# A change to a kernel

A Trainium2 kernel in raw Bass. Each change is traced through the code before it is run; then its result is given, and at the end why.

## The inputs

From the reference program:

~~~python
D_MODEL = 1024
BATCH = 1
SEQ = 512
DEPTH = 2
N_BRANCHES = 4
BRANCH_WIDTH = D_MODEL // 4
HEAD_DIM = 64
N_HEADS = BRANCH_WIDTH // HEAD_DIM
HGRN_CHUNK = 64
IDX_HEADS = 8
IDX_DIM = 32
TOPK_MAX = 256
Q_BLOCK = 128
ROPE_THETA = 10000.0
RWKV_W_LORA = 32
RWKV_A_LORA = 32
RWKV_V_LORA = 32
RWKV_G_LORA = 64
RWKV_COLS = 3 * BRANCH_WIDTH + RWKV_W_LORA + RWKV_A_LORA + RWKV_G_LORA
D_FF = 4 * D_MODEL
NORM_EPS = 1e-6
RWKV_GN_EPS = 64e-5
MASK_VALUE = -1e30
COL_SIZES = (
    BRANCH_WIDTH, BRANCH_WIDTH, BRANCH_WIDTH, BRANCH_WIDTH,
    BRANCH_WIDTH, BRANCH_WIDTH, BRANCH_WIDTH,
    IDX_HEADS * IDX_DIM, IDX_DIM, IDX_HEADS,
    RWKV_COLS,
    BRANCH_WIDTH, BRANCH_WIDTH, BRANCH_WIDTH, N_HEADS,
    N_BRANCHES * D_MODEL,
)
IN_COLS = sum(COL_SIZES)
kernel_name = 'hybrid_gated_hgrn2_dsa_rwkv7_fox'
F32 = jnp.float32
_drawn_inputs = setup_inputs
def setup_inputs(seed: int = 0) -> dict:
    key = jax.random.key(seed)
    ks = jax.random.split(key, 32)
    W = BRANCH_WIDTH
    def nrm(k, shape, scale):
        return scale * jax.random.normal(k, shape, F32)
    def gain(k, n):
        return 1.0 + nrm(k, (DEPTH, n), 0.02)
    return {
        'x': nrm(ks[0], (BATCH, SEQ, D_MODEL), 1.0),
        'norm_mix_pre': gain(ks[1], D_MODEL),
        'norm_mix_post': gain(ks[2], D_MODEL),
        'norm_mlp_pre': gain(ks[3], D_MODEL),
        'norm_mlp_post': gain(ks[4], D_MODEL),
        'w_in': nrm(ks[5], (DEPTH, D_MODEL, IN_COLS), D_MODEL ** -0.5),
        'w_branch': nrm(ks[6], (DEPTH, N_BRANCHES, W, D_MODEL), W ** -0.5),
        'w_out': nrm(ks[7], (DEPTH, D_MODEL, D_MODEL), D_MODEL ** -0.5),
        'hgrn_lb_logits': nrm(ks[8], (DEPTH, W), 1.0),
        'hgrn_norm_w': gain(ks[9], HEAD_DIM),
        'fox_f_bias': 2.0 + nrm(ks[10], (DEPTH, N_HEADS), 0.5),
        'rwkv_mu': jax.random.uniform(ks[11], (DEPTH, RWKV_COLS), F32),
        'rwkv_w0': -3.0 + nrm(ks[12], (DEPTH, W), 1.0),
        'rwkv_w2': nrm(ks[13], (DEPTH, RWKV_W_LORA, W), 0.5 * RWKV_W_LORA ** -0.5),
        'rwkv_a0': nrm(ks[14], (DEPTH, W), 0.5),
        'rwkv_a2': nrm(ks[15], (DEPTH, RWKV_A_LORA, W), RWKV_A_LORA ** -0.5),
        'rwkv_g2': nrm(ks[16], (DEPTH, RWKV_G_LORA, W), RWKV_G_LORA ** -0.5),
        'rwkv_k_k': 0.85 + nrm(ks[17], (DEPTH, W), 0.05),
        'rwkv_k_a': 1.0 + nrm(ks[18], (DEPTH, W), 0.05),
        'rwkv_r_k': nrm(ks[19], (DEPTH, N_HEADS, HEAD_DIM), 0.1),
        'rwkv_ln_w': gain(ks[20], W),
        'rwkv_ln_b': nrm(ks[21], (DEPTH, W), 0.02),
        'rwkv_v0': nrm(ks[22], (DEPTH - 1, W), 0.5),
        'rwkv_v1': nrm(ks[23], (DEPTH - 1, W, RWKV_V_LORA), W ** -0.5),
        'rwkv_v2': nrm(ks[24], (DEPTH - 1, RWKV_V_LORA, W), RWKV_V_LORA ** -0.5),
        'w_up': nrm(ks[25], (DEPTH, D_MODEL, D_FF), D_MODEL ** -0.5),
        'w_down': nrm(ks[26], (DEPTH, D_FF, D_MODEL), D_FF ** -0.5),
    }
def setup_inputs(seed=0):
    import zlib
    import numpy as np
    out = dict(_drawn_inputs(seed))
    spreads = {}
    factors = {'norm_mlp_pre': 2.72,
     'norm_mlp_post': 2.907,
     'hgrn_norm_w': 13.517,
     'rwkv_ln_w': 19.107,
     'rwkv_ln_b': 18.539,
     'norm_mix_post': 2.749,
     'fox_f_bias': 5.521,
     'rwkv_r_k': 4.058}
    for name, (base, spread) in spreads.items():
        noise = np.random.default_rng([zlib.crc32(name.encode()), seed]).standard_normal(out[name].shape)
        drawn = base * np.exp(spread * noise) if base else spread * noise
        out[name] = jnp.asarray(drawn.astype(out[name].dtype))
    for name, factor in factors.items():
        out[name] = (out[name] * factor).astype(out[name].dtype)
    return out
~~~

## The kernel

This version passes the check below. Parts that the changes do not touch are left out, as marked.

~~~python
import numpy as np
import concourse.bass as bass
from concourse import mybir
from contextlib import ExitStack
LAYERS, T, D = 2, 512, 1024
P = 128
KT = D // P
W = D // 4
HD = 64
H = W // HD
NT = T // P
FT = W // P
IH, IDIM, TOPK = 8, 32, min(256, T // 4)
# ... lines 14 to 40 left out
DENSE = [(name, i) + UNIT[name] for name, i0, i1 in ORDER for i in range(i0, i1)]
MLP0 = len(DENSE)
BANK0 = -MLP0 % 4
INDEX = {(n, i): k for k, (n, i, _, _) in enumerate(DENSE)}
# ... lines 45 to 68 left out
SLOT = [slot_of(c) for c in range(CHUNKS)]
# ... lines 70 to 74 left out
assert all(SLOT[CHUNK_OF[INDEX[(n, 0)]]] < SLOTS - 1 for n in ("ai", "bv", "dv"))
BEFORE = [max((b for b in range(c) if SLOT[b] == SLOT[c]), default=None) for c in range(CHUNKS)]
OUT0 = CHUNK_OF[INDEX[("out", 0)]]
# ... lines 78 to 83 left out
def schedule():
    reach, taken, gated = {}, {}, {}
    at = 0
    def place(key, steps, limit):
        nonlocal at
        at = max(at, min(at + steps, END[INDEX[limit]]))
        reach[key], taken[key], gated[key] = at, at - TAKE_LAG, at - GATE_LAG
    def all_of(key, last):
        nonlocal at
        end = END[INDEX[last]]
        at = max(at, end)
# ... lines 95 to 97 left out
    for lv in range(8):
        place(("a_level", lv), FILL["a_level"][lv], ("cl", 0))
    for c in range(NT + 1):
        place(("a_keys", c), FILL["a_keys"], ("cl", 0))
    for c in range(NT):
        place(("a_chunk", c), FILL["a_chunk"], ("cl", 0))
    for i in range(2):
        place(("a_norm", i), FILL["a_norm"], ("cl", 0))
    all_of("B", ("bv", 1))
    for r in range(7):
        place(("b_rope", r), FILL["b_rope"][r], ("branch0", KT - 1))
    for i in range(3 * IH):
        place(("b_ix", i), FILL["b_ix"], ("branch0", KT - 1))
    for r in range(TOPK // 8):
        place(("b_topk", r), FILL["b_topk"][r // 8] + 2 * (r == TOPK // 8 - 1), ("gate1", 3))
    taken[("b_topk", TOPK // 8 - 1)] = at
    held = at
    for i in range(16):
        for n in range(2):
            place(("b_att", i, n), FILL["b_att"][n][i % 2], ("gate1", 3))
            taken[("b_att", i, n)] = held
    all_of("C", ("gate1", 3))
    place("c_start", FILL["c_start"], ("gate2", 2))
    for i in range(2):
        place(("c_prep", i), FILL["c_prep"][i], ("gate2", 2))
    for g in range(NT // 2):
        for n in range(2):
            place(("c_mask", g, n), FILL["c_mask"][n], ("gate2", 2))
        for lv in range(1, 7):
            for n in range(2):
                place(("c_level", g, lv, n), FILL["c_level"][n], ("gate2", 2))
        for c in (2 * g, 2 * g + 1):
            for i in range(4 - c % 2):
                place(("c_out", c, i), FILL["c_out"][c % 2][i], ("gate2", 2))
    for i in range(2):
        place(("c_norm", i), FILL["c_norm"], ("dv", 1))
    all_of("D", ("gate2", 3))
    for i in range(4):
        place(("d_prep", i), FILL["d_prep"][i], ("gate3", 3))
    taken[("d_prep", 3)] = at
    held = at
    for i in range(16):
        for n in range(2):
            place(("d_att", i, n), FILL["d_att"][n], ("gate3", 3))
            taken[("d_att", i, n)] = held
    all_of("branches", ("branch3", KT - 1))
# ... lines 144 to 150 stand in the diff
PC, _n = {}, 0
for name, n in (("pre", 8), ("post", 8), ("mpre", 8), ("mpost", 8), ("hgw", 1), ("lb0", 2), ("lb1", 2),
                ("foxb", 1), ("mu", 7), ("w0", 2), ("a0", 2), ("kk", 2), ("ka", 2), ("rk", 2), ("lnw", 2),
                ("lnb", 2), ("v0", 2), ("flag", 1)):
    PC[name] = _n
# ... lines 156 to 159 left out
for name, n in (("ones", P), ("eps", 1), ("ident", P), ("blk", P), ("roth", P), ("roti", P), ("rep", P), ("reprot", P),
# ... lines 161 to 165 left out
LEVELS = [2 ** i for i in range(7)]
NM = len(LEVELS) * P + (len(LEVELS) - 1) * HD
def constants():
    c = np.zeros((P, NCON), np.float32)
    i, j = np.arange(P)[:, None], np.arange(P)[None, :]
    put = lambda name, v: c.__setitem__((slice(None), slice(CC[name], CC[name] + v.shape[1])), v)
    put("ident", (i == j) * 1.0)
    put("ones", np.ones((P, P)))
    put("blk", (i // HD == j // HD) * 1.0)
    def rot(dim):
        half, r = dim // 2, j % dim
        return np.where((r < half) & (i == j + half), -1.0, 0.0) + np.where((r >= half) & (i == j - half), 1.0, 0.0)
# ... lines 178 to 191 left out
    m, low = np.zeros((P, len(LEVELS), P), np.float32), np.zeros((P, len(LEVELS) - 1, HD), np.float32)
    for k, n in enumerate(LEVELS):
# ... lines 194 to 208 left out
    def at(self, layer, k):
        return self.handle, layer * self.per_layer + k
    def up(self, times=1):
        self.count += times
        return self.handle, 1
def trunk_kernel(nc, x_in, wproj, wmerge, wrest, par_in, con_in, mask_in, rope_in, out):
# ... lines 215 to 217 left out
    MUL, ADD, SUB = ALU.mult, ALU.add, ALU.subtract
    ctx = ExitStack()
    with ctx:
# ... lines 221 to 230 left out
        def signal(name, per_layer):
            signals.append(Signal(ctx.enter_context(nc.semaphore(name)), name, per_layer))
            return signals[-1]
        x = sb("x", [P, KT, T])
        hn = [sb(f"hn_{n}", [P, KT, T], f32r) for n in ("hi", "lo")]
        y0 = nc.sbuf_base
        y = [sb(f"y_{n}", [P, 2, FT, T], f32r) for n in ("hi", "lo")]
# ... lines 238 to 248 left out
        slab = sb("slab", [P, 20, FT * T])
        assert nc.sbuf_base == slab0 + 20 * FT * T * 4
        wx = [nc.alloc_sbuf_tensor_at(f"wx_{n}", [P, 2, CH], dt, offset=slab0 + i * FT * T * 4)
              for n, dt, i in (("hi", f32r, 4), ("lo", f32r, 6), ("raw", f32, 6))]
        wy = [nc.alloc_sbuf_tensor_at(f"wy_{n}", [P, 2, CH], dt, offset=y0 + i * 2 * FT * T * 4)
              for n, dt, i in (("hi", f32r, 0), ("lo", f32r, 1), ("raw", f32, 1))]
# ... lines 255 to 258 left out
        cum = [nc.alloc_sbuf_tensor_at(f"cum_{n}", [P, T], f32r, offset=slab0 + (4 * FT + i) * T * 4) for i, n in enumerate(("hi", "lo"))]
        xsq = mix
        u = [nc.alloc_sbuf_tensor_at(f"u_{n}", [P, KT, T], f32r, offset=slab0 + (8 + 4 * i) * FT * T * 4)
             for i, n in enumerate(("hi", "lo"))]
# ... lines 263 to 277 left out
        ps = [ctx.enter_context(nc.psum_tensor(f"bank{i}", [P, 512], f32)) for i in range(8)]
        def S(i, half=None):
            v = slab[:, i, :].rearrange("p (t n) -> p t n", t=FT)
            return v if half is None else v[:, half, :]
        def C(name, lo=0, hi=P, n=P):
            return con[lo:hi, CC[name]:CC[name] + n]
        def pcol(name, i=0, lo=0, hi=P):
            return par[lo:hi, PC[name] + i:PC[name] + i + 1]
        def gain_col(name, m):
            return npre[:, m:m + 1] if name == "npre" else pcol(name, m)
        def heads(ap):
            return ap.rearrange("p (h t) -> p h t", t=P)
        def over_heads(ap):
            return ap[:, None, :].to_broadcast([P, H, P])
        def over_pair(ap):
            return ap[:, None, :].to_broadcast([P, 2 * H, P])
        def halves(ap, n, half):
# ... lines 295 to 303 stand in the diff
            m = len(LEVELS) * P + k * HD
            return msk[:, m:m + HD]
        def eyes(n):
            return C("eye2", n=HD)[:, None, :].to_broadcast([P, n, HD])
        def half(i):
            return slab[:, i // 2, (i % 2) * T:(i % 2 + 1) * T]
        c_lt = [half(24), rstd[:, :]]
        c_halves = [half(25), half(26), half(27), half(28), y_f[:, 0, :], half(31)]
        c_turned = half(29)
# ... lines 313 to 364 left out
        a_ln = signal("a_log_gate_ready", 1)
        a_sig = signal("a_sigmoids_ready", 4)
        a_diff = signal("a_decay_exponents_ready", 7)
        a_exp = signal("a_decays_ready", 7)
        a_ops = signal("a_level_operands_ready", 8)
# ... lines 370 to 377 stand in the diff
        a_o_used = signal("a_outputs_taken", NT)
        a_su = signal("a_state_update_ready", NT)
        a_st = signal("a_state_ready", NT + 1)
        a_sq = signal("a_squared", 2)
        a_ss = signal("a_sum_ready", 2)
# ... lines 383 to 390 left out
        b_rope = signal("b_rope_done", 7)
        b_ix = signal("b_index_scores_ready", IH * 3)
# ... lines 393 to 463 left out
        def _(sp):
# ... lines 465 to 487 left out
            for layer in layers():
                def rows(src, per_layer, at, n=1):
                    return src[layer * per_layer + at:layer * per_layer + at + n]
                for c in range(SLOTS + EXTRA, MLP_CHUNK0):
# ... lines 492 to 497 left out
                    elif name == "out":
# ... lines 499 to 503 left out
                        if i == 3:
                            sp.wait_ge(*dense_done.at(layer, INDEX[("branch3", KT - 1)] + 1))
# ... lines 506 to 531 left out
        def _(pe):
# ... lines 533 to 535 left out
            for L in layers():
# ... lines 537 to 559 left out
                def dense(place_):
                    for s_ in range(step[0], REACH[place_]):
# ... lines 562 to 571 left out
                        if kind == "tm":
                            tt = 2 * i + k // 4
                            pair = SLOT[c - i]
# ... lines 575 to 586 left out
                def enter():
                    for n in range(2):
                        for pair in (1 - n, n):
                            if n == 0 and (L or pair == 0):
                                pe.wait_ge(*w_split.at(L, 4 - 2 * pair))
                            for k in range(KT):
# ... lines 593 to 597 left out
                                if pair == 1 - n:
                                    pe.wait_ge(*h_ready.at(L, n * KT + k + 1))
                                for d in (2 * pair, 2 * pair + 1):
# ... lines 601 to 603 left out
                                if (n, pair, k) == (0, 1, 2) and L:
                                    last_half(L - 1)
                                if (n, pair, k) == (1, 1, 3):
                                    pe.wait_ge(*entry_added.at(L, 1))
                                    mm(ps[5][:, :], C("ones"), xsq[:, 0, :]).then_inc(*sumsq.up())
# ... lines 609 to 615 left out
                def half_sum(b, n, first, last, *terms):
                    for k, term in enumerate(terms):
                        ins = mm(ps[b][:, HALF[n]], C("ones"), term[:, HALF[n]], start=first and k == 0, stop=last and k == len(terms) - 1)
                    if last:
                        ins.then_inc(*sumsq.up())
                def attention(which, q, k, v, pt):
                    base = 16 * which
                    def logits(p):
# ... lines 624 to 628 left out
                        for side in range(2):
                            lo = side * HD
                            ins = mm(ps[4 + side][:, 0:n], q[lo:lo + HD, t, b * P:(b + 1) * P], k[lo:lo + HD, t, 0:n],
# ... lines 632 to 637 left out
                    def transposed(i):
# ... lines 639 to 641 left out
                        for j in range(i // H + 1):
                            ins = pe.transpose(ps[6][:, j * P:(j + 1) * P], S(6 + i % 4 // 2, i % 2)[:, j * P:(j + 1) * P],
                                               C("ident"))
# ... lines 645 to 659 left out
                    dense(("d_prep", 2) if which else ("b_topk", TOPK // 8 - 3))
                    logits(1)
                    dense(("d_prep", 3) if which else ("b_topk", TOPK // 8 - 1))
# ... lines 663 to 680 left out
                def lora_out(i_, b):
                    lo = i_ // FT * 32
                    t = i_ % FT
                    mm(ps[b][:, :], lora[lo:lo + 32, t * P:(t + 1) * P], S(15, 0)[lo:lo + 32, :], start=True, stop=True)\
# ... lines 685 to 689 left out
                for tt in range(NT):
                    ins = pe.transpose(ps[7][:, tt * P:(tt + 1) * P], rstd[:, tt * P:(tt + 1) * P], C("ident"))
                ins.then_inc(*rstd_tr.up())
                dense("A")
                pe.wait_ge(*rstd_col.at(L, 1))
                pe.wait_ge(*dve_took.at(L, TAKEN_BY["dve"][INDEX[("aq", 1)]]))
                k_ = S(1)
# ... lines 697 to 731 stand in the diff
                for c in range(NT):
                    pe.wait_ge(*a_st.at(L, c + 1))
                    pe.wait_ge(*a_tr_used.at(L, c + 1))
                    if c:
                        pe.wait_ge(*a_o_used.at(L, c))
                    for t in range(FT):
                        for lo in (0, HD):
                            mm(ps[5][lo:lo + HD, t * P:(t + 1) * P], st[lo:lo + HD, t, :], S(6)[lo:lo + HD, t, c * P:(c + 1) * P],
# ... lines 740 to 746 stand in the diff
                        lo, t = (h % 2) * HD, h // 2
                        ins = mm(ps[6][lo:lo + HD, t * HD:(t + 1) * HD], kh_[:, c, h * HD:(h + 1) * HD],
                                 v_[:, c, h * HD:(h + 1) * HD], start=True, stop=True)
                    ins.then_inc(*a_su.up())
                    dense(("a_chunk", c))
                dense(("a_norm", 0))
                pe.wait_ge(*a_sq.at(L, 2))
                for t in range(FT):
                    mm(ps[4 + t][:, :], C("blk"), S(19, t), start=True, stop=True).then_inc(*a_ss.up())
                dense(("a_norm", 1))
                dense("B")
                pe.wait_ge(*a_var.at(L, 1))
                pe.wait_ge(*act_took.at(L, TAKEN_BY["act"][INDEX[("bs", 0)]]))
                for tt in range(NT):
                    ins = pe.transpose(ps[7][:, tt * P:(tt + 1) * P], small[:, tt * P:(tt + 1) * P], C("ident"))
                ins.then_inc(*b_iwt.up())
                for r, (src, t, con_name) in enumerate(((8, 0, "roth"), (8, 1, "roth"), (9, 0, "roth"), (9, 1, "roth"),
                                                        (11, 0, "roti"), (11, 1, "roti"))):
                    if r >= 2:
                        pe.wait_ge(*b_rope.at(L, r - 1))
                    mm(ps[4 + r % 2][:, :], C(con_name), S(src, t), start=True, stop=True).then_inc(*b_rot.up())
                    dense(("b_rope", r))
                mm(ps[6][:, :], C("rep", 0, IDIM), small[0:IDIM, :], start=True, stop=True).then_inc(*b_rep.up())
                pe.wait_ge(*b_rope.at(L, 5))
                mm(ps[4][:, :], C("reprot", 0, IDIM), small[0:IDIM, :], start=True, stop=True).then_inc(*b_rot.up())
                dense(("b_rope", 6))
                pe.wait_ge(*b_rope.at(L, 7))
                pe.wait_ge(*b_iwc.at(L, 1))
                n_ix = 0
                for b in range(1, NT):
                    for t in range(2):
                        if n_ix:
                            pe.wait_ge(*b_relu.at(L, n_ix))
                        for j in range(4):
                            lo = j * IDIM
                            mm(ps[4 + j][:, 0:(b + 1) * P], S(11)[lo:lo + IDIM, t, b * P:(b + 1) * P],
                               S(0, 1)[lo:lo + IDIM, 0:(b + 1) * P], start=True, stop=True).then_inc(*b_ix.up())
                        n_ix += 4
                        dense(("b_ix", n_ix - 1))
# ... lines 786 to 791 left out
                dense("C")
# ... lines 793 to 807 left out
                for t in range(FT):
                    pe.wait_ge(*c_sq.at(L, t + 1))
                    mm(ps[4 + t][:, :], C("blk"), S(5, t), start=True, stop=True).then_inc(*c_ss.up())
                dense(("c_prep", 0))
                for t in range(FT):
# ... lines 813 to 815 left out
                    mm(ps[6 + t][:, :], C("blk"), S(0, t), start=True, stop=True).then_inc(*c_ss.up())
# ... lines 817 to 819 left out
                for src in (8, 5, 14):
                    for half in range(2):
                        if n_tr >= 4:
                            pe.wait_ge(*(c_trv if n_tr % 2 else c_tru).at(L, 1))
                        for cc in range(2):
                            for t in range(FT):
                                ins = pe.transpose(ps[4 + (n_tr + 2) % 4][:, cc * 256 + t * P:cc * 256 + (t + 1) * P],
                                                   S(src)[:, t, (2 * half + cc) * P:(2 * half + cc + 1) * P], C("ident"))
# ... lines 828 to 834 left out
                def pairwise(c, a_, b_, banks, col0, last=True):
                    cs = slice(c * P, (c + 1) * P)
                    for t in range(FT):
                        for side in range(2):
                            lo = side * HD
                            ins = mm(banks[side][:, col0 + t * P:col0 + (t + 1) * P],
                                     a_[lo:lo + HD, t, cs], b_[lo:lo + HD, t, cs], start=True, stop=True)
                            if last and t == FT - 1:
                                ins.then_inc(*c_m.up())
                for g in range(NT // 2):
# ... lines 845 to 859 left out
                    for e in range(2 * FT):
                        t, c = e % FT, c0 + e // FT
                        for side in range(2):
                            ls = slice(side * HD, (side + 1) * HD)
                            for r in range(2):
                                rs, ts_ = slice(r * HD, (r + 1) * HD), slice(c * P + r * HD, c * P + (r + 1) * HD)
# ... lines 866 to 921 left out
                    for c in (2 * g, 2 * g + 1):
                        cs = slice(c * P, (c + 1) * P)
# ... lines 924 to 943 left out
                        for h in range(H):
                            hs = slice(h * HD, (h + 1) * HD)
# ... lines 946 to 953 left out
                        def pair(t):
# ... lines 955 to 960 left out
                        for t in range(FT):
                            ts_ = slice(t * P, (t + 1) * P)
# ... lines 963 to 967 left out
                        for t in range(FT):
                            ts_ = slice(t * HD, (t + 1) * HD)
# ... lines 970 to 985 left out
                for t in range(FT):
                    mm(ps[4 + t][:, :], C("blk"), S(3, t), start=True, stop=True).then_inc(*c_mean.up())
                dense(("c_norm", 0))
                for t in range(FT):
# ... lines 990 to 992 left out
                    mm(ps[6 + t][:, :], C("blk"), S(5, t), start=True, stop=True).then_inc(*c_var.up())
# ... lines 994 to 1009 left out
                pe.wait_ge(*act_took.at(L, TAKEN_BY["act"][INDEX[("dv", 1)]]))
# ... lines 1011 to 1061 left out
                for n in range(2):
                    for pair in range(2):
                        if n == 0:
                            pe.wait_ge(*w_split.at(L, MLP_CHUNK0 + 2 * pair + 2))
# ... lines 1066 to 1083 left out
                mm(ps[1][:, :], C("ones"), xsq[:, 0, :]).then_inc(*sumsq.up())
# ... lines 1085 to 1100 left out
        def _(act):
# ... lines 1102 to 1134 left out
            for L in layers():
# ... lines 1136 to 1160 left out
                place = [0]
                def gate_free(n, m):
                    g = n * 2 + m // 4 - 1
                    if g >= 0:
                        n_, m_ = g // 2, g % 2 * 4 + m % 4
                        if n_:
                            act.wait_ge(*merged.at(L, (n_ - 1) * KT + m_ + 1))
                        else:
                            act.wait_ge(*product.at(L, TAKEN_BY["dve"][INDEX[("branch0", m_)]]))
# ... lines 1170 to 1196 left out
                def split_to(last):
                    for d in range(split_at[0], last):
                        c = CHUNK_OF[d]
                        if c and (d == FIRST_OF[c] if DENSE[d][2] == "br" else d + 1 == MLP0 or CHUNK_OF[d + 1] > c):
                            hi_part(c + AHEAD)
                    split_at[0] = max(split_at[0], last)
# ... lines 1203 to 1205 left out
                def norm_rstd(total, done, b, cols=slice(0, T), **bias):
# ... lines 1207 to 1210 left out
                def attention(which, pt):
# ... lines 1212 to 1226 left out
                    take(("d_prep", 2) if which else ("b_topk", TOPK // 8 - 2))
                    exps(2)
                    exps(3)
                    take(("d_prep", 3) if which else ("b_topk", TOPK // 8 - 1))
# ... lines 1231 to 1257 left out
                def attn_out(which, b):
                    act.wait_ge(*at_pv.at(L, which * NT + b + 1))
                    if b == 0 and which:
                        act.wait_ge(*dense_done.at(L, INDEX[("branch1", KT - 1)] + 1))
# ... lines 1262 to 1269 left out
                split_to(INDEX[("aq", 0)] + 1)
                norm_rstd(1, 1, 5, bias=C("eps", n=1))
                act.wait_ge(*lb_in.at(L, 1))
                fn(col[:, 7, 0:4], col[:, 6, 0:4], ACT.Exp).then_inc(*lb_exp.up())
                split_to(INDEX[("aq", 1)] + 1)
                take_steps(END[INDEX[("aq", 0)]])
                split_to(INDEX[("ag", 0)] + 1)
# ... lines 1277 to 1286 left out
                E = [slab[:, i, :] for i in (5, 18)]
                act.wait_ge(*a_diff.at(L, 1))
                fn(E[0], E[0], ACT.Exp).then_inc(*a_exp.up())
                for m in range(1, 3):
                    norm_hi(m)
                split_to(INDEX[("ag", 1)] + 1)
                act.wait_ge(*a_diff.at(L, 2))
                fn(E[1], E[1], ACT.Exp).then_inc(*a_exp.up())
                for m in range(3, 5):
                    norm_hi(m)
# ... lines 1297 to 1306 stand in the diff
                    if lv == 3:
                        act.wait_ge(*a_kd.at(L, 1))
                        fn(slab[:, 6, :], slab[:, 2, :], ACT.Exp)
                        fn(slab[:, 19, :], slab[:, 19, :], ACT.Exp).then_inc(*a_kde.up())
                act.wait_ge(*a_ops.at(L, 8))
                act.dma_start(slab[:, 1:3, :].rearrange("p a n -> p (a n)"), rope_in).then_inc(rope_in_.handle, 16)
                rope_in_.count += 16
                kh_ = slab[:, 7, :].rearrange("p (c n) -> p c n", c=NT)
                for c in range(NT):
                    act.wait_ge(*a_tr.at(L, c + 1))
                    fn(kh_[:, c, :], ps[4][:, 0:256], ACT.Copy).then_inc(*a_tr_used.up())
                    take(("a_keys", c + 1))
                for c in range(NT):
# ... lines 1320 to 1322 left out
                    take(("a_chunk", c))
# ... lines 1324 to 1326 left out
                take(("a_norm", 0))
# ... lines 1328 to 1332 left out
                take(("b_rope", 0))
# ... lines 1334 to 1336 left out
                for r in range(1, 7):
                    take(("b_rope", r))
                n_ix = 0
                for b in range(1, NT):
                    for j in range(IH):
                        n = (b + 1) * P
                        act.wait_ge(*b_ix.at(L, n_ix + 1))
# ... lines 1344 to 1347 left out
                        take(("b_ix", n_ix - 1))
                take(("b_topk", TOPK // 8 - 3))
# ... lines 1350 to 1357 left out
                take("C")
# ... lines 1359 to 1369 left out
                split_to(INDEX[("gate1", 4)] + 1)
# ... lines 1371 to 1386 left out
                for c in range(NT):
# ... lines 1388 to 1390 left out
                    for k_ in range(11) if c % 2 == 0 else ():
                        act.wait_ge(*c_xx.at(L, 11 * g + k_ + 1))
                        lv = k_ // 2 + 1
                        n = LEVELS[lv]
                        if k_ == 10:
                            ins = fn(heads(XT_)[0:HD, :, HD:P], ps[6][0:HD, :].rearrange("p (h n) -> p h n", h=2 * H), ACT.Copy)
                        elif k_ % 2 == 0:
                            rs = slice(0, P if lv < 5 else HD)
                            ins = fn(halves(X_[rs, :], n, 0), packed(ps[5][rs, 0:256], n), ACT.Copy)
                        elif lv == 1:
                            ins = fn(c_turned, ps[6][:, :], ACT.Copy)
                        elif lv == 5:
                            for r in range(2):
                                rs = slice(r * HD, (r + 1) * HD)
                                ins = fn(heads(XT_)[rs, :, rs], packed(ps[6][rs, :], HD), ACT.Copy)
# ... lines 1406 to 1436 left out
                fn(s5, s5, ACT.Ln, bias=C("ones", SM_F, SM_F + H, 1)).then_inc(*d_ln.up())
# ... lines 1438 to 1555 left out
        def _(pool):
            pool.memset(v1st[:, :, :], 0.0).then_inc(cleared, 1)
            for L in layers():
                def lo_pieces(s_):
                    for n in range(4):
                        cs = slice(n * W, (n + 1) * W)
# ... lines 1562 to 1606 left out
        def _(dve):
# ... lines 1608 to 1613 left out
            for i, (n, k0, k1) in enumerate(X_PARTS):
# ... lines 1615 to 1620 left out
                for at in ((0, 1), (2, 3), (), ())[i]:
                    c = ENTRY[at]
                    lo, raw, hi = wchunk(1, SLOT[c]), wload(SLOT[c]), wchunk(0, SLOT[c]).bitcast(f32)
                    start = 0
                    if i == 0:
                        dve.wait_ge(first_half_hi, at + 1)
                        tt(lo[:, 0:T], raw[:, 0:T], hi[:, 0:T], SUB).then_inc(first_half_split, 1)
                        start = T
                    dve.wait_ge(w_hi_done.handle, at + 1)
                    tt(lo[:, start:CH], raw[:, start:CH], hi[:, start:CH], SUB).then_inc(w_split.handle, 1)
            dve.wait_ge(once, ONCE)
            dve.tensor_copy(ident_r, C("ident"))
            dve.tensor_copy(cneg_r, C("cneg"))
            dve.tensor_copy(sel_r, C("sel", n=H)).then_inc(tables_rounded, 1)
# ... lines 1635 to 1637 left out
            for L in layers():
# ... lines 1639 to 1647 left out
                def residual_enter(done, src, gain, part, split_gain, first, n, between={}, enter=True):
# ... lines 1649 to 1657 left out
                    def lo(m):
# ... lines 1659 to 1661 left out
                    for m in range(KT + 2):
# ... lines 1663 to 1668 left out
                        if m > 1 and enter:
                            lo(m - 2)
                def split(src, hi, lo, sig):
                    link(dve.tensor_copy(hi, src))
                    tt(lo, src, hi.bitcast(f32), SUB).then_inc(*sig.up())
                place = [0]
                def gated(place_):
                    gated_to(GATED_TO[place_])
                def gated_to(steps):
                    while place[0] < MLP0 and END[place[0]] <= steps:
                        d = place[0]
                        name, m, kind, _ = DENSE[d]
                        if kind == "br":
                            n, g_ = int(name[-1]), tmp[:, m % 4, :]
                            dve.wait_ge(*dense_done.at(L, d + 1))
                            dve.wait_ge(*act_took.at(L, TAKEN_BY["act"][INDEX[(f"gate{n}", m)]]))
# ... lines 1685 to 1687 left out
                        place[0] += 1
# ... lines 1689 to 1695 left out
                def blocks(ap, n):
                    return ap.rearrange("p (b two n) -> p b two n", two=2, n=n)
                def taken_raw(name, i):
                    d = INDEX[(name, i)]
# ... lines 1700 to 1730 left out
                ins.then_inc(*a_prep.up())
                for t in range(FT):
                    ins = ts(S(1, t), S(1, t), lb[:, 1, t:t + 1], None, MUL)
                ins.then_inc(*a_ops.up())
                link(dve.memset(st[:, :, :], 0.0), a_st)
                taken_raw("aq", 1)
# ... lines 1737 to 1743 stand in the diff
                    beta = bb[:, :, 0, n - 1:n].to_broadcast([P, nb, n])
                    tt(ee[:, :, 0, :], beta, bb[:, :, 0, :], SUB)
                    tt(ee[:, :, 1, :], bb[:, :, 1, :], beta, SUB).then_inc(*a_diff.up())
                def decayed(lv):
                    n = LEVELS[lv]
                    dve.wait_ge(*a_exp.at(L, lv + 1))
                    ee = blocks(E[lv % 2], n)
                    tt(ee[:, :, 0, :], ee[:, :, 0, :], blocks(k_, n)[:, :, 0, :], MUL)
# ... lines 1752 to 1757 left out
                exponents(LEVELS[0])
# ... lines 1759 to 1761 left out
                decayed(0)
                exponents(LEVELS[1])
                for m in (3, 4):
                    norm_raw(m)
                    norm_lo(m - 1)
# ... lines 1767 to 1790 stand in the diff
                        dve.wait_ge(*a_sig.at(L, 4))
                        link(tt(slab[:, 3, :], slab[:, 3, :], slab[:, 19, :], MUL))
                        tt(slab[:, 19, :].rearrange("p (b n) -> p b n", n=P), bc[:, :, P - 1:P].to_broadcast([P, FT * NT, P]), bc, SUB)\
                            .then_inc(*a_kd.up())
                    elif lv == 4:
# ... lines 1796 to 1798 left out
                    elif lv == 5:
                        tt(slab[:, 19, :], slab[:, 19, :], k_, MUL).then_inc(*a_kops.up())
# ... lines 1801 to 1815 left out
                dve.wait_ge(*act_took.at(L, TAKEN_BY["act"][INDEX[("bv", 1)]]))
                dve.wait_ge(*rope_in_.at(L, 16))
                r_ = 0
                for src, cs in ((S(8), 1), (S(9), 1), (S(11), 2)):
                    for t in range(FT):
                        dve.wait_ge(*b_rot.at(L, r_ + 1))
                        link(tt(S(0, 0), ps[4 + r_ % 2][:, :], S(cs, 1), MUL))
                        link(tt(src[:, t, :], src[:, t, :], S(cs, 0), MUL))
                        link(tt(src[:, t, :], src[:, t, :], S(0, 0), ADD), b_rope)
                        gated(("b_rope", r_))
# ... lines 1826 to 1830 left out
                link(tt(S(0, 1), S(0, 1), S(0, 0), ADD), b_rope)
# ... lines 1832 to 1835 left out
                for b in range(1, NT):
                    n = (b + 1) * P
                    sc = scores(b)
                    for j in range(IH):
# ... lines 1840 to 1847 left out
                        gated(("b_ix", n_ix - 1))
                    link(tt(sc[:, b * P:n], sc[:, b * P:n], C("cneg"), ADD))
# ... lines 1850 to 1854 left out
                def softmax(which, bias, around, between=()):
                    base = 16 * which
                    def out_lo(b):
                        dve.wait_ge(*y_hi.at(L, which * NT + b + 1))
                        tb = slice(b * P, (b + 1) * P)
# ... lines 1860 to 1881 left out
                    for p in range(8):
# ... lines 1883 to 1892 left out
                        if p < len(between):
                            if p == 0:
                                dve.wait_ge(*act_took.at(L, TAKEN_BY["act"][INDEX[("cl", 0)]]))
# ... lines 1896 to 1976 left out
                dve.wait_ge(*dense_done.at(L, INDEX[("branch0", KT - 1)] + 1))
                dve.tensor_copy(packed(X_, HD), eyes(2 * H))
                dve.tensor_copy(heads(XT_), over_pair(C("ident")))
# ... lines 1980 to 1982 left out
                def mask_pairs(pairs, side, bank_, name):
                    pair = pairs.rearrange("p (m t two n) -> p m t two n", m=2, two=2, n=P)
                    mask = C(name)[:, None, None, :].to_broadcast([P, 2, FT, P])
                    tt(pair[:, :, :, side, :], bank_[:, :].rearrange("p (m t n) -> p m t n", m=2, n=P), mask, MUL).then_inc(*c_mu.up())
                def mask_one(into, side, bank_, col0, name):
                    mask = C(name)[:, None, :].to_broadcast([P, FT, P])
                    tt(by_parity(into, side), bank_[:, col0:col0 + 256].rearrange("p (t n) -> p t n", n=P), mask, MUL).then_inc(*c_mu.up())
                for g in range(NT // 2):
# ... lines 1991 to 2000 left out
                    for side in range(2):
                        dve.wait_ge(*c_m.at(L, 12 * g + side + 7))
                        carry_wait()
                        dve.copy_predicated(by_parity(X_, side, HD), lower_level(0)[:, None, :].to_broadcast([P, 2 * FT, HD]),
                                            packed(ps[6 + side][:, 0:256], HD)).then_inc(*c_mu.up())
# ... lines 2006 to 2010 left out
                    for lv in range(1, 7):
# ... lines 2012 to 2014 left out
                        else:
# ... lines 2016 to 2018 left out
                            dve.copy_predicated(halves(c_pps[lv % 2], n, 0).rearrange("p (h b) n -> p h b n", h=2 * H), mask,
                                                packed(ps[4][:, 0:256], n).rearrange("p (h b) n -> p h b n", h=2 * H)).then_inc(*c_ppu.up())
# ... lines 2021 to 2028 left out
                            dve.tensor_copy(heads(XT_), over_pair(C("ident")))
# ... lines 2030 to 2066 left out
                dve.wait_ge(*dense_done.at(L, INDEX[("branch0", KT - 1)] + 1))
# ... lines 2068 to 2166 left out
def pack_weights(inputs):
# ... lines 2168 to 2172 left out
    for l in range(LAYERS):
# ... lines 2174 to 2182 left out
        for n in range(4):
            for i in range(KT):
                cs = slice(P * i, P * (i + 1))
# ... lines 2186 to 2232 left out
~~~

## The check

Each version is built for the chip and then run in the instruction-level simulator with its race detector on. The run must end, and the outputs must be finite and agree with the reference within bounds. A version can fail by a data race, a semaphore race, a deadlock, NaN or inf, wrong values, a read of memory that it has not written, or a refusal by the build. The simulator fills memory that was never written with NaN and refuses most reads of bytes that still belong to an earlier tile.

## Change 1, to the kernel above

~~~diff
--- before.py
+++ after.py
@@ -144,7 +144,7 @@
     all_of("rest", ("out", KT - 1))
     return reach, taken, gated
 TAKE_LAG, GATE_LAG = 4, 2
-FILL = {"a_level": (8, 8, 8, 8, 8, 8, 8, 8), "a_keys": 2, "a_chunk": 2, "a_norm": 4, "b_rope": (8, 4, 4, 3, 3, 3, 3), "b_ix": 1, "b_topk": (5, 6),
+FILL = {"a_level": (8, 7, 10, 8, 8, 8, 8, 7), "a_keys": 2, "a_chunk": 2, "a_norm": 4, "b_rope": (8, 4, 4, 3, 3, 3, 3), "b_ix": 1, "b_topk": (5, 6),
         "b_att": ((1, 1), (1, 0)), "c_start": 4, "c_prep": (16, 13), "c_mask": (2, 3), "c_level": (2, 2), "c_out": ((1, 1, 2, 2), (1, 1, 0)), "c_norm": 4,
         "d_prep": (20, 10, 5, 5), "d_att": (1, 1)}
 REACH, TAKEN_TO, GATED_TO = schedule()
@@ -295,9 +295,9 @@
             return ap.rearrange("p (b two n) -> p b two n", two=2, n=n)[:, :, half, :]
         def packed(ap, n):
             return ap.rearrange("p (b n) -> p b n", n=n)
-        def level_half(k, n):
+        def level_half(k, n, nh):
             v = halves(msk[:, k * P:(k + 1) * P], n, 1)
-            return v[:, None, :, :].to_broadcast([P, H, P // (2 * n), n])
+            return v[:, None, :, :].to_broadcast([P, nh, P // (2 * n), n])
         def level(k):
             return over_heads(msk[:, k * P:(k + 1) * P])
         def lower_level(k):
@@ -370,8 +370,8 @@
         a_kd = signal("a_key_exponents_ready", 1)
         a_kde = signal("a_key_decays_ready", 1)
         a_kops = signal("a_chunk_operands_ready", 1)
-        a_sc = signal("a_scores_ready", 8 * NT)
-        a_sc_used = signal("a_scores_taken", 8 * NT)
+        a_sc = signal("a_scores_ready", NT + 7 * 2)
+        a_sc_used = signal("a_scores_taken", NT + 7 * 2)
         a_tr = signal("a_keys_transposed", 4)
         a_tr_used = signal("a_keys_taken", 4)
         a_o = signal("a_outputs_ready", NT)
@@ -697,35 +697,39 @@
                 for lv in range(8):
                     dense(("a_level", lv))
                     pe.wait_ge(*a_ops.at(L, lv + 1))
-                    for pair in (0, 2):
-                        if lv:
-                            pe.wait_ge(*a_sc_used.at(L, (lv - 1) * NT + pair + 2))
-                        for i in range(4):
-                            c, t = pair + i // 2, i % 2
-                            cs = slice(c * P, (c + 1) * P)
-                            for b in (pair, pair + 1):
-                                lo = (b % 2) * HD
+                    n, E = LEVELS[lv - 1], S((5, 18)[(lv - 1) % 2])
+                    if lv:
+                        pe.wait_ge(*a_sc_used.at(L, NT + 2 * max(0, lv - 2)))
+                    for i in range(2 * NT):
+                        c, t = i // 2, i % 2
+                        for side in range(2):
+                            hs, bank_ = slice(side * HD, (side + 1) * HD), ps[4 + (2 * (i // NT) if lv == 0 else lv % 2 * 2) + side]
+                            for r in range(1 if lv == 7 else 2):
+                                rs, ts_ = slice(r * HD, (r + 1) * HD), slice(c * P + r * HD, c * P + (r + 1) * HD)
                                 if lv == 0:
-                                    ins = mm(ps[4 + b][:, i * P:(i + 1) * P], k_[lo:lo + HD, t, cs], S(0)[lo:lo + HD, t, cs],
+                                    ins = mm(bank_[rs, i % NT * P:(i % NT + 1) * P], k_[hs, t, ts_], S(0)[hs, t, c * P:(c + 1) * P],
+                                             start=True, stop=True)
+                                elif lv < 7:
+                                    m = i * HD + r * HD // 2
+                                    ins = mm(packed(bank_[rs, m:m + HD // 2], n), E[hs, t, ts_], halves(E[hs, t, ts_], n, 1),
                                              start=True, stop=True)
                                 else:
-                                    n, E = LEVELS[lv - 1], S((5, 18)[(lv - 1) % 2])
-                                    ins = mm(packed(ps[4 + b][:, i * HD:(i + 1) * HD], n), E[lo:lo + HD, t, cs],
-                                             halves(E[lo:lo + HD, t, cs], n, 1), start=True, stop=True)
-                                if i == 3:
-                                    ins.then_inc(*a_sc.up())
+                                    ins = mm(bank_[rs, i * HD:(i + 1) * HD], E[hs, t, ts_], E[hs, t, c * P + HD:(c + 1) * P],
+                                             start=True, stop=True)
+                            if i == 2 * NT - 1 or lv == 0 and i == NT - 1:
+                                ins.then_inc(*a_sc.up())
                 dense(("a_keys", 0))
                 pe.wait_ge(*a_kops.at(L, 1))
                 for c in range(NT):
                     if c == 0:
-                        pe.wait_ge(*a_sc_used.at(L, 8 * NT))
+                        pe.wait_ge(*a_sc_used.at(L, NT + 7 * 2))
                     else:
                         pe.wait_ge(*a_tr_used.at(L, c))
                     for t in range(FT):
                         ins = pe.transpose(ps[4][:, t * P:(t + 1) * P], S(19)[:, t, c * P:(c + 1) * P], C("ident"))
                     ins.then_inc(*a_tr.up())
                     dense(("a_keys", c + 1))
-                AT = [slab[:, 16 + c // 2, (c % 2) * T:(c % 2 + 1) * T] for c in range(NT)]
+                AT = [slab[:, 16 + side, :].rearrange("p (e n) -> p e n", n=P) for side in range(2)]
                 v_ = slab[:, 4, :].rearrange("p (c n) -> p c n", c=NT)
                 kh_ = slab[:, 7, :].rearrange("p (c n) -> p c n", c=NT)
                 pe.wait_ge(*act_took.at(L, TAKEN_BY["act"][INDEX[("ai", 1)]]))
@@ -740,7 +744,7 @@
                                start=t == 0, stop=False)
                     for h in range(H):
                         lo, t = (h % 2) * HD, h // 2
-                        at_ = AT[2 * (c // 2) + h % 2][:, (c % 2 * 2 + t) * P:(c % 2 * 2 + t + 1) * P]
+                        at_ = AT[h % 2][:, 2 * c + t, :]
                         ins = mm(ps[5][lo:lo + HD, t * P:(t + 1) * P], v_[:, c, h * HD:(h + 1) * HD], at_, start=False, stop=t == FT - 1)
                     ins.then_inc(*a_o.up())
                     for h in range(H):
@@ -1297,10 +1301,12 @@
                 take_steps(END[INDEX[("ag", 1)]])
                 for m in range(5, KT):
                     norm_hi(m)
+                split_to(INDEX[("ai", 0)] + 1)
                 take("A")
                 take(("a_level", 0))
                 for lv in range(1, 8):
                     if 1 < lv < 7:
+                        split_to(place[0] + 1)
                         act.wait_ge(*a_diff.at(L, lv + 1))
                         fn(E[lv % 2], E[lv % 2], ACT.Exp).then_inc(*a_exp.up())
                     take(("a_level", lv))
@@ -1737,7 +1743,7 @@
                 norm_raw(0)
                 b_, q_, k_ = (slab[:, i, :] for i in (2, 0, 1))
                 E = [slab[:, i, :] for i in (5, 18)]
-                AT = [slab[:, 16 + c // 2, (c % 2) * T:(c % 2 + 1) * T] for c in range(NT)]
+                AT = [slab[:, 16 + side, :].rearrange("p (e n) -> p e n", n=P) for side in range(2)]
                 def exponents(n):
                     bb, ee = blocks(b_, n), blocks(E[LEVELS.index(n) % 2], n)
                     nb = FT * T // (2 * n)
@@ -1767,24 +1773,31 @@
                 taken_raw("ag", 1)
                 norm_raw(5)
                 norm_lo(4)
-                for c in range(NT):
-                    dve.wait_ge(*a_sc.at(L, c + 1))
-                    tt(heads(AT[c]), heads(ps[4 + c][:, :]), over_heads(C("ident")), MUL).then_inc(*a_sc_used.up())
                 for m in (6, 7):
                     norm_raw(m)
                     norm_lo(m - 1)
                 norm_lo(KT - 1)
+                for half in range(2):
+                    for side in range(2):
+                        dve.wait_ge(*a_sc.at(L, 2 * half + side + 1))
+                        tt(AT[side][:, half * NT:(half + 1) * NT, :], heads(ps[4 + 2 * half + side][:, :]), over_heads(C("ident")), MUL)\
+                            .then_inc(*a_sc_used.up())
                 bc = b_.rearrange("p (b n) -> p b n", n=P)
                 for lv in range(1, 8):
                     if lv < 7:
                         decayed(lv)
-                    for c in range(NT):
-                        dve.wait_ge(*a_sc.at(L, lv * NT + c + 1))
+                    n_ = LEVELS[lv - 1]
+                    for side in range(2):
+                        dve.wait_ge(*a_sc.at(L, NT + 2 * (lv - 1) + side + 1))
                         carry_wait()
-                        n_ = LEVELS[lv - 1]
-                        dve.copy_predicated(halves(AT[c], n_, 1).rearrange("p (h b) n -> p h b n", h=H),
-                                            level_half(lv - 1, n_), packed(ps[4 + c][:, 0:256], n_)
-                                            .rearrange("p (h b) n -> p h b n", h=H)).then_inc(*a_sc_used.up())
+                        bank_ = ps[4 + lv % 2 * 2 + side]
+                        if lv == 7:
+                            dve.wait_ge(*a_sc_used.at(L, NT + 6 * 2))
+                            dve.tensor_copy(AT[side][0:HD, :, HD:P], packed(bank_[0:HD, :], HD)).then_inc(*a_sc_used.up())
+                        else:
+                            dve.copy_predicated(AT[side].rearrange("p e (b two n) -> p e b two n", two=2, n=n_)[:, :, :, 1, :],
+                                                level_half(lv - 1, n_, 2 * NT), packed(bank_[:, :], n_).rearrange("p (e b) n -> p e b n", e=2 * NT))\
+                                .then_inc(*a_sc_used.up())
                     if lv < 6:
                         exponents(LEVELS[lv + 1])
                     if lv == 1:
~~~

### Trace

1. The hunks in order.
   - `FILL["a_level"]` becomes (8, 7, 10, 8, 8, 8, 8, 7).
   - `level_half` takes a head count `nh`.
   - `a_sc` and `a_sc_used` go from 32 per layer to NT + 14 = 18.
   - The PE score loop is split into 64-token pieces, with banks 4-7 at level 0 and two alternating banks afterwards.
   - The transpose wait becomes NT + 7*2.
   - `AT` becomes two views [P, 8, 128] of slab 16 and 17, and the PE read index follows.
   - ACT gains `split_to` calls.
   - DVE moves its level-0 masks after the norms, takes each level in two instructions, and does level 7 as a plain copy.

2. `FILL`. The new tuple sums to 64, and so did eight 8s. Cumulative reaches are 8, 15, 25, 33, 41, 49, 57, 64 against 8, 16, 24, 32, 40, 48, 56, 64. `REACH`, `TAKEN_TO` and `GATED_TO` are all derived from the same table, so everything after the levels keeps its position. The engines drift at most one step from the former positions inside the levels.

3. `level_half(lv - 1, n_, 2 * NT)`. The mask view is [P, 64/n, n], broadcast to [P, 8, 64/n, n]. The destination is `AT[side]` as "p e (b two n)", which at half 1 is [P, 8, 64/n, n]. The bank is 512/n groups split by e=8, giving [P, 8, 64/n, n]. At n=1 all are [P, 8, 64, 1], and at n=32 all are [P, 8, 2, 32]. The shapes agree. The only printed caller passes three arguments; any other caller would be on an unprinted line.

4. Count of `a_sc`. The condition `i == 2 * NT - 1 or lv == 0 and i == NT - 1` fires at level 0 for i=3 (sides 0, 1) and i=7 (sides 0, 1), which makes 4. Later levels fire at i=7 only, 2 each, so the total is 4+14=18. DVE waits `2 * half + side + 1` = 1..4 in that order, then `NT + 2 * (lv - 1) + side + 1`: 5, 6 at level 1, 11, 12 at level 4, 17, 18 at level 7. `a_sc_used` also rises by 4 and then 2 per level, to 18. Both match `per_layer`.

5. Bank reuse. Odd levels use banks 6, 7 and even ones use 4, 5. PE waits `NT + 2 * max(0, lv - 2)`. Level 1 waits 4 (level 0 fully taken). Level 2 waits 4, and banks 4, 5 were last written at level 0. Level 3 waits 6 (level 1 taken). Level 7 waits 14 = 4 + 2*5 (level 5 taken, banks 6, 7). The transposes into `ps[4]` wait for 18. No bank is rewritten before it is taken, and while DVE reads one pair PE writes the other. Within a level, DVE starts on side 0 after that side's last matmul while PE may still write side 1, which is another bank.

6. Row tiles. `hs` puts side 0 at row 0 and side 1 at row 64. The Trainium skill's PSUM page warns that different row tiles must not write one bank at once; `+ side` gives each row tile its own bank. The two `r` pieces write partitions 0-63 and 64-127 of that bank, which are column tiles on disjoint partitions. This closes.

7. Are bytes read that this level never wrote? For levels 1-6, `m = i * HD + r * HD // 2`. With i=0, r=0 covers partitions 0-63, columns 0-31, and r=1 covers partitions 64-127, columns 32-63. DVE reads all 128 partitions by 512 columns. The other quarters hold older data, but level 0 wrote every bank of 4-7 over columns 0-511 in both partition halves, so they are written and finite. `start=True` clears bits, not data, as that skill page states. The mask for n up to 32 pairs key and query inside one 2n block, hence inside one 64-token half. The stale quarters are cross-half pairs and stay unselected. The 32 packed columns per half are that half's upper pieces in order, matching the destination.

8. Level 7: `range(1 if lv == 7 else 2)` leaves r=0, keys 0-63 against queries 64-127, into partitions 0-63 at columns `i * HD`. `AT[side][0:HD, :, HD:P]` is [64, 8, 64], and `packed(bank_[0:HD, :], HD)` is [64, 8, 64]. The n=64 mask selects that whole quadrant, so the plain copy is equivalent. The operand is S(5), which `decayed(6)` produced.

9. Does the weaker PE wait break same-engine ordering on `AT`? Formerly a level's scores implied that the previous level's scores were taken. Now PE runs one level ahead, and DVE's successive writes of `AT[side]` have overlapping footprints. Level 1 is still ordered through PE's wait for 4. At levels 2-6, `decayed(lv)` first waits `a_exp` lv+1. ACT sends that after `a_diff` lv+1, raised by the exponents issued behind the level lv-1 copies on DVE's FIFO queue. Level 7 has neither exponents nor `decayed`, and there `dve.wait_ge(*a_sc_used.at(L, NT + 6 * 2))` asks for 16 = 4 + 12, exactly all of level 6. For side 1 the value is already past 16. The only engine that raises it is DVE, so no other increment can meet it.

10. `E` buffers: `exponents(LEVELS[lv + 1])` rewrites `E[(lv + 1) % 2]`, which PE reads at level lv. It sits after both `a_sc` waits of that level, and side 1's last matmul is PE's last read. Matmuls complete in order, so it is safe.

11. `AT` consumers. Level 0 puts c = i // 2 and t = i % 2 at e = i, with `half * NT` plus `i % NT` giving the same e. PE reads `AT[h % 2][:, 2 * c + t, :]`, where h % 2 is the side. Slabs 16 and 17 are the same bytes as before, and PE passes the wait for 18 before reading them.

12. Moved level-0 masks. DVE now runs the norms first, and these need ACT's `norm_hi`. ACT issues those for m=5..7 before the new `split_to` and `take("A")`. PE's level-0 scores do not wait for the masks; level 1 does, through 4. No cycle shows.

13. New `split_to` on ACT. Could splitting before the Exp of level lv hang? `split_to(place[0] + 1)` advances at most to the next unit to be taken, and `split_at` is monotone. If its chunk needs that unit's dense work, PE reaches `REACH[("a_level", lv)]` before waiting `a_ops` lv+1. `taken` is the previous reach minus 4, and the next level adds at least 7. So an 8-step unit ends by the previous reach plus 4 and PE can finish it. `hi_part`, `AHEAD` and unit lengths are on lines left out, and this is the least proven point.

14. Weighing. Counts, banks, shapes and masks close. The riskiest new access is the level-7 copy over `AT`, closed by the wait for NT + 12; the whole-bank read is closed by level 0's full writes. A hang from the earlier weight splits remains possible only through unseen lines. The forecast is that the version passes.

Verdict before the run: it passes the check (chance of passing: 84 in 100).

### Result

The version passed the check. It also gave the right result on a Trainium2 chip.

## Why change 1 passed

A near version failed with a data race:

~~~text
RaceCondition: Single-core race (core 0)
WRITE(slab) without proper synchronization with prior op WRITE(slab) which is DVE instruction #118, but this WRITE is only synchronized with DVE instructions through #117.
Prior Instruction I-16504 : DVE CopyPredicated out=[dt.float32@slab_set+16416:[[20480, 128], [64, 16], [1, 32]]] in=[dt.uint8@msk_set+672:[[1280, 128], [0, 8], [64, 2], [1, 32]], dt.float32@bank4_set:[[512, 128], [1, 512]]]  update:S[a_scores_taken]++1
Current Instruction I-16510 : DVE TensorCopy out=[dt.float32@slab_set+16448:[[20480, 64], [128, 8], [1, 64]]] in=[dt.float32@bank6_set:[[512, 64], [1, 512]]]  update:S[a_scores_taken]++1
~~~

From that version to this one:

~~~diff
--- before.py
+++ after.py
@@ -1793,4 +1793,5 @@
                         bank_ = ps[4 + lv % 2 * 2 + side]
                         if lv == 7:
+                            dve.wait_ge(*a_sc_used.at(L, NT + 6 * 2))
                             dve.tensor_copy(AT[side][0:HD, :, HD:P], packed(bank_[0:HD, :], HD)).then_inc(*a_sc_used.up())
                         else:
~~~

The likeliest break was write order on `AT`. PE's wait `NT + 2 * max(0, lv - 2)` lets level 7 scores start once `a_sc_used` reaches 14, so their `a_sc` arrival proves level 5 taken, not level 6.

For levels 2 to 6, `decayed(lv)` still orders the writes: it waits for an `a_exp` that follows exponents queued behind the previous level's copies. Level 7 calls neither.

The message shows exactly this gap. The prior write is `CopyPredicated` from bank4 with 32-wide runs, which is level 6, side 0. The current one is `TensorCopy` from bank6 on 64 partitions, which is level 7, side 0. They overlap in `AT[0]` on partitions 0-63, columns 96-127 of each block, and synchronisation reached #117, not #118.

The added `dve.wait_ge(*a_sc_used.at(L, NT + 6 * 2))` asks for 4 + 12 = 16, both level 6 copies. The rule, from the message, is that overlapping DVE writes need proved completion; program order alone did not satisfy the checker. The Vector skill page likewise warns that same-engine order does not make a dependent read safe. The near version on a chip: not run.

The trace in hindsight. The forecast was right, and step 9 decided it by naming the level 7 wait. One phrase there is false: "For side 1 the value is already past 16". The printed wait guarantees at least 16; side 0's increment to 17 may still be pending. The conclusion stands.

Recounted: level reaches, 18 signals per layer, PE waits of 4, 6 and 14, and the 512 columns level 0 writes per bank all hold. Step 13 rested on left-out unit lengths, `hi_part` and `AHEAD`; the passing runs, simulator and chip, settle that doubt about a hang for this version. The chip's right result also supports steps 6 and 7 on row tiles and stale quarters.

To carry over. When a relaxed cross-engine wait lets a producer run a level ahead, check which wait still proves the consumer's previous overlapping writes complete at every level, especially the last, where the loop skips its usual helper calls.
